# A change to a kernel

A Trainium2 kernel in raw Bass. Each change is traced through the code before it is run; then its result is given, and at the end why.

## The inputs

From the reference program:

~~~python
D_MODEL = 1024
BATCH = 1
SEQ = 256
DEPTH = 1
CHUNK = 64
Q_BLOCK = 128
RMS_EPS = 1e-6
ROPE_THETA = 10000.0
MAX_STREAM_OFFSET_CHUNKS = 512
DA_HEADS = 8
DA_HEAD_DIM = 64
DA_QK_WIDTH = DA_HEADS * 2 * DA_HEAD_DIM
DA_V_DIM = 2 * DA_HEAD_DIM
DA_V_WIDTH = DA_HEADS * DA_V_DIM
MLA_HEADS = 8
MLA_Q_RANK = 384
MLA_KV_RANK = 256
MLA_NOPE_DIM = 128
MLA_ROPE_DIM = 64
MLA_V_DIM = 128
MLA_QK_DIM = MLA_NOPE_DIM + MLA_ROPE_DIM
MLA_V_WIDTH = MLA_HEADS * MLA_V_DIM
IN_SPLITS = (DA_QK_WIDTH, DA_QK_WIDTH, DA_V_WIDTH, MLA_Q_RANK, MLA_KV_RANK, MLA_ROPE_DIM,
             D_MODEL, D_MODEL)
IN_COLS = sum(IN_SPLITS)
D_FF = ((8 * D_MODEL // 3 + 255) // 256) * 256
RET_HEADS = 8
RET_QK_DIM = 64
RET_V_DIM = 128
DSA_HEADS = 8
DSA_HEAD_DIM = 64
DSA_KV_LATENT = 128
IDX_HEADS = 8
IDX_DIM = 64
IDX_TOPK = 256
N_BUCKETS = 32
MAX_DISTANCE = 128
N_GROUPS = 4
EXPERTS_PER_GROUP = 4
N_EXPERTS = N_GROUPS * EXPERTS_PER_GROUP
EXPERT_FF = 256
EXPERT_TOPK = 2
MOE_BLOCK = 4096
def setup_inputs(seed=0):
    out = dict(first_inputs(seed))
    for name, value in second_inputs(seed + 1).items():
        if name != "x":
            out[name + "_2"] = value
    return out
def setup_inputs(seed=0):
    import zlib
    import numpy as np
    out = dict(_drawn_inputs(seed))
    spreads = {}
    factors = {'q_a_norm': 6.802,
     'kv_a_norm': 4.676,
     'b_ada_2': 8.0,
     'norm_mix_g_2': 5.597,
     'ret_gn_g_2': 8.0,
     'dsa_kv_norm_g_2': 8.0,
     'rel_bias_2': 6.849,
     'b_gate_2': 8.0,
     'norm_ffn_g_2': 5.275,
     'b_group_router_2': 8.0,
     'b_expert_router_2': 8.0}
    for name, (base, spread) in spreads.items():
        noise = np.random.default_rng([zlib.crc32(name.encode()), seed]).standard_normal(out[name].shape)
        drawn = base * np.exp(spread * noise) if base else spread * noise
        out[name] = __import__('jax').numpy.asarray(drawn.astype(out[name].dtype))
    for name, factor in factors.items():
        out[name] = (out[name] * factor).astype(out[name].dtype)
    return out
~~~

## The kernel

This version passes the check below. Parts that the changes do not touch are left out, as marked.

~~~python
from contextlib import ExitStack
import numpy as np
import concourse.bass as bass
from concourse import mybir
F32 = mybir.dt.float32
F32R = mybir.dt.float32r
I32 = mybir.dt.int32
ALU = mybir.AluOpType
ACT = mybir.ActivationFunctionType
AX = mybir.AxisListType
P = 128
D = 1024
S = 256
NT = S // P
DK = D // P
CHUNK = 64
HEADS = 8
W = 512
UK = 2
UW = UK * W
NSLOT = 4
LEAD = 3
# ... lines 23 to 25 left out
GN_EPS = 1e-5
# ... lines 27 to 30 left out
C_W = QR + KVR + ROPE
QKV_W = 3 * D
DFF = 2816
EW = 256
N_FFN = DFF // EW
# ... lines 36 to 44 stand in the diff
SC_W = P + S
# ... lines 46 to 63 stand in the diff
EARLY_AFTER = (36, 37, 38, 49, 52, 56, 57, 59, 62, 63, 64, 65, 66, 67, 68, 69)
EARLY_HEADS = 5
C_ID, C_DIST, C_COS2, C_SIN2, C_FREQ, C_W4, C_W16, C_END = 0, 128, 512, 576, 640, 672, 676, 692
# ... lines 67 to 104 left out
def plan_blocks():
    order = [(f"in{n}", DK, "act") for n in (0, 1, 2, 3, 6, 7, 4, 5)]
# ... lines 107 to 116 left out
    blocks, number, unit, count = {}, 0, 0, {"act": 0, "dve": 0}
    names = []
    for name, nk, engine in order:
# ... lines 120 to 123 left out
        units = -(-nk // UK)
# ... lines 125 to 130 left out
def plan_turns():
    order = [(f"x1.{g}", "dve") for g in range(4)]
# ... lines 133 to 154 left out
    order += [(f"x2.{g}", "dve") for g in range(4)]
# ... lines 156 to 165 stand in the diff
            order.append((f"dsp{h - 1}", "act"))
# ... lines 167 to 174 left out
    for number, (name, engine) in enumerate(order):
# ... lines 176 to 179 left out
BLOCKS, BLOCK_NAMES, N_UNITS = plan_blocks()
TURNS, TURN_NAMES = plan_turns()
# ... lines 182 to 185 left out
PAIR_W = MLA_QK + NOPE
# ... lines 187 to 247 left out
class Counted:
    def __init__(self, engine, done):
        self.engine, self.done, self.n = engine, done, 0
    def __call__(self, instruction):
        self.mark(instruction)
        self.wait()
    def mark(self, instruction):
        self.n += 1
        instruction.then_inc(self.done, 1)
    def wait(self):
        self.engine.wait_ge(self.done, self.n)
def two_blocks(nc, ins, consts, one_hot_d, small_d, lambda_d, router_d, rel_rows, out):
    ctx = ExitStack()
    with ctx:
        homes = {}
        def sb(name, shape, dt=F32):
            homes[name] = -(-nc.sbuf_base // 32) * 32
            return ctx.enter_context(nc.sbuf_tensor(name, shape, dt))
        def rounded(home, shape):
            return nc.alloc_sbuf_tensor_at(f"{home}_r", shape, F32R, offset=homes[home])
        def psum(name, shape):
# ... lines 269 to 274 stand in the diff
        x = sb("x", [P, NT, D])
        a_hi = sb("a_hi", [P, DK, S], F32R)
# ... lines 277 to 306 stand in the diff
        arena_r = rounded("arena", [P, N_ARENA])
        probs_r = rounded("probs", [P, 3, S])
        lin = psum("lin", [P, 4, W])
        turn = psum("turn", [P, 2, W])
        sco = psum("sco", [P, 2, W])
        ident = cst[:, C_ID:C_ID + P]
        def carve(at, *dims):
            n = int(np.prod(dims))
            v = arena[:, at:at + n]
            if len(dims) == 2:
                v = v.rearrange("p (a b) -> p a b", b=dims[1])
            return v, at + n
# ... lines 319 to 321 left out
        lat, at3 = carve(at2, NT, C_W)
# ... lines 323 to 331 left out
        q_roped = [lat[:, t, 0:W] for t in range(NT)]
# ... lines 333 to 339 stand in the diff
        assert max(at4, bt3) <= N_ARENA
        dv = zz[:, :, DQ:DQ + 2 * 64]
# ... lines 342 to 347 left out
        xn_lo, xn_hi = (arena_r[:, 2 * a * D:2 * (a + 1) * D].rearrange("p (t n) -> p t n", t=NT) for a in range(2))
# ... lines 349 to 355 stand in the diff
        extra = probs[:, 1, :, :].rearrange("p a n -> p (a n)")
        member, chosen = arena[:, 5224:5240], arena[:, 5240:5248]
# ... lines 358 to 385 left out
        def lo_tiles(u, n=1):
            if u < U_MOE:
                return w_lo[:, u % NSLOT:u % NSLOT + n, :]
# ... lines 389 to 395 stand in the diff
        side_bank = {f"gather{k}": b[:, 0:n_small * P] for k, b in enumerate(
# ... lines 397 to 403 left out
        def st(name, a=0, n=None):
            at, size = cols[name]
            return stat[:, at + a:at + (size if n is None else a + n)]
        jobs = {}
        at, n_act, n_dve = ss_at, 0, 0
# ... lines 409 to 423 left out
        def rstd(name, t):
            if name not in jobs:
                name, t = f"{name}.{t}", 0
            at = jobs[name][1] + jobs[name][4] + t
            return stat[:, at:at + 1]
# ... lines 429 to 434 stand in the diff
        freed = {"act": sem("turn_bank_freed_by_act"), "dve": sem("turn_bank_freed_by_dve")}
# ... lines 436 to 441 left out
        bias_in = sem("b_ada_landed")
# ... lines 443 to 458 left out
        ret_scaled = sem("retention_rows_scaled")
        ret_done = sem("retention_rows_ready")
        tanh_ready = sem("gates_tanh_ready")
        sq_act = sem("squares_by_act")
        var_dve = sem("variances_by_dve")
# ... lines 464 to 473 left out
        lat_ready = sem("normalised_latents_ready")
        roped_qk = sem("rotations_by_pool_ready")
# ... lines 476 to 484 left out
        ret_scored = sem("retention_scores_ready")
        decay = sem("retention_decays_ready")
        decayed = sem("decayed_scores_ready")
        idx_scored = sem("index_scores_ready")
        relud = sem("index_scores_rectified")
        idx_acc = sem("index_scores_summed")
        bv_in = sem("relative_rows_stored")
        bv_copied = sem("relative_rows_repeated")
        rel_in = sem("relative_tiles_landed")
        bm_ready = sem("biased_mask_ready")
        mask_ready = sem("selection_ready")
# ... lines 496 to 578 left out
        def _(sp):
# ... lines 580 to 719 left out
            for name in BLOCK_NAMES[BLOCK_NAMES.index("in6"):BLOCK_NAMES.index("pb1") + 1]:
                _, u0, units, _, _ = BLOCKS[name]
# ... lines 722 to 747 left out
            sp.wait_ge(evac["dve"], BLOCKS["gt3"][4])
# ... lines 749 to 764 left out
        def rotate(engine, step, temp, v, cos, sin, nsin, groups, out=None):
# ... lines 766 to 775 left out
        def _(pool):
            step = Counted(pool, pool_step)
            step(pool.memset(st("neg_half"), -0.5))
            pool.memset(ones[:, :], 1.0).then_inc(mod_clear, 1)
# ... lines 780 to 787 stand in the diff
            with nc.allow_non_contiguous_dma(reason="a column a K tile, a position a partition"):
                pool.dma_start(pos_i[:, :], ins["positions"].rearrange("a (t p) -> p (a t)", p=P))\
# ... lines 790 to 793 left out
            pool.dma_start(router[:, :, :], router_d.rearrange("(k p) n -> p k n", p=P)).then_inc(consts_in, 16)
            pool.dma_start(probs[:, 1, 0, 0:S], bass.AP(lambda_d.tensor, 0, [[0, P], [1, S]])).then_inc(consts_in, 16)
            pool.dma_start(small[:, :], bass.AP(small_d.tensor, 0, [[0, P], [1, SM_END]])).then_inc(consts_in, 16)
# ... lines 797 to 802 stand in the diff
                number, at, width, eps, n, n_act, n_dve, tokens = jobs[name]
                source = stat[:, at:at + tokens]
                if name.startswith("ret"):
                    pool.wait_ge(var_dve, n_dve)
# ... lines 807 to 818 left out
            def norm_jobs(first, last):
                for name in JOB_NAMES[JOB_NAMES.index(first):JOB_NAMES.index(last) + 1]:
                    norm_job(name)
# ... lines 822 to 826 left out
            for n in range(4):
                pool.wait_ge(evac["act"], n + 1)
# ... lines 829 to 834 left out
            pool.nop().then_inc(roped_qk, 1)
# ... lines 836 to 838 left out
            pool.wait_ge(freed["act"], TURNS["bv"][2])
            pool.dma_start(bass.AP(rel_rows.tensor, 0, [[REL_W, HEADS], [1, REL_W]]), probs_t[0:HEADS, 1, :])\
                .then_inc(bv_in, 16)
            def ada_early(n):
# ... lines 843 to 848 stand in the diff
                    pool.wait_ge(early_scaled, n - EARLY_HEADS + 1)
# ... lines 850 to 863 left out
            for n in range(EARLY_HEADS, 2 * DK):
# ... lines 865 to 870 stand in the diff
                    .then_inc(wo_mean, 1)
            norm_jobs("x2.0", "x2.1")
# ... lines 873 to 884 left out
            for n in range(2):
                pool.wait_ge(evac["act"], BLOCKS["jn0"][4] + n)
                for t in range(NT):
                    rotate(pool, step, tmp, zz[:, t, n * W:(n + 1) * W].rearrange("p (g a n) -> p g a n", g=8, a=2),
# ... lines 889 to 895 stand in the diff
                tiles = bass.AP(rel_rows.tensor, a * 4 * REL_W + P - 1,
                                [[rel_row - 1, P], [REL_W, 4], [1, S]])
                pool.dma_start(zz[:, a, 0:4 * S].rearrange("p (h n) -> p h n", h=4), tiles).then_inc(rel_in, 16)
            def biased_mask(h):
                if h >= 2:
                    pool.wait_ge(copied, h - 1)
                b = probs[:, h % 2, 1, :]
# ... lines 903 to 917 stand in the diff
            pool.dma_start(extra[:, 0:X_END], consts[:, C_END:C_END + X_END]).then_inc(extra_in, 16)
            for t in range(NT):
                pool.wait_ge(sq_act, jobs["v.0"][5] - 2 + t + 1)
                pool.tensor_scalar(ss(f"v.{t}", 0), ss(f"v.{t}", 0), 1.0 / D, EPS, ALU.mult, ALU.add)\
                    .then_inc(v_mean, 1)
            def last_mean(t):
                pool.wait_ge(sq_act, jobs[f"fin.{t}"][5] - 1)
# ... lines 925 to 936 left out
        def _(act):
# ... lines 938 to 964 left out
            def split_to(n):
                while split_at[0] < min(n, N_UNITS):
                    split(split_at[0])
                    split_at[0] += 1
            def fill(n, until=None):
                end = unit_at[0] + n if until is None else BLOCKS[until][1] + BLOCKS[until][2]
                while unit_at[0] < end:
                    split_to(unit_at[0] + LEAD + 1)
                    unit_at[0] += 1
                    for name in BLOCK_NAMES:
                        if BLOCKS[name][1] + BLOCKS[name][2] == unit_at[0]:
                            if BLOCKS[name][3] == "act":
                                evacuate(name)
                        if name in ("gt0", "gt1", "gt2") and sum(BLOCKS[name][1:3]) + 2 == unit_at[0]:
                            gate_tanh(name)
# ... lines 980 to 986 left out
            def evacuate(name):
                number, u0, units, _, _ = BLOCKS[name]
# ... lines 989 to 998 left out
                if name in TURNED_HEADS:
                    for j in range(2):
                        h = 4 * n + 2 * j
                        if kind == "uq":
                            dst = q_t[:, h:h + 2, :].rearrange("p h n -> p (h n)")
# ... lines 1004 to 1062 left out
            def bank_of(name):
                return turn[:, TURNS[name][0] % 2, :]
# ... lines 1065 to 1076 left out
            def turned_copy(name, targets):
                act.wait_ge(turned, TURNS[name][0] + 1)
                for dst, src, scale in targets:
                    i = act.activation(dst, src, ACT.Copy, scale=scale)
                i.then_inc(freed["act"], 1)
            def squares(name, sources):
                for a, src in enumerate(sources):
                    if sq_at[0]:
                        act.wait_ge(sq_act, sq_at[0])
                    sq_at[0] += 1
                    junk = act_junk[:, 0:int(np.prod(src.shape[1:]))]
                    if len(src.shape) == 3:
                        junk = junk.rearrange("p (a n) -> p a n", a=src.shape[1])
                    act.activation(junk, src, ACT.Square, accum_out=ss(name, a)).then_inc(sq_act, 1)
# ... lines 1091 to 1157 left out
            def ada_out(n0, n1):
                for n in range(n0, n1):
                    turned_copy(f"ad{n}", [(mod[:, n * W:(n + 1) * W], bank_of(f"ad{n}"), 1.0)])
# ... lines 1161 to 1314 left out
            def u_square(name, n, source):
                act.wait_ge(sq_act, sq_at[0])
                sq_at[0] += 1
                act.activation(act_junk[:, 0:W], source, ACT.Square, accum_out=ss(name, n)).then_inc(sq_act, 1)
            def u_rooted(label, t, number):
# ... lines 1320 to 1322 left out
                act.activation(rstd(label, t), ss(name, 1), ACT.Sqrt, scale=1.0 / D, bias=ss(name, 0)).then_inc(u_root, 1)
# ... lines 1324 to 1340 left out
            act.activation(mod[:, 8 * W:9 * W], lin[:, 2, :], ACT.Copy).then_inc(early_out, 1)
# ... lines 1342 to 1350 left out
            for n in range(2):
# ... lines 1352 to 1394 stand in the diff
                b = bank_of(f"rto{n}")
                for t in range(NT):
                    i = act.activation(zz[:, t, RV + n * P:RV + (n + 1) * P], b[:, P * t:P * t + P], ACT.Identity,
                                       scale=rstd(f"ret{n}", t), bias=ss(f"ret{n}", 2 * t))
# ... lines 1399 to 1417 stand in the diff
                    if i == 0:
# ... lines 1419 to 1439 left out
                act.wait_ge(turned, TURNS[f"dso{h}"][0] + 1)
                act.activation(b_hi[r, h // 2, :], bank_of(f"dso{h}")[r, 0:S], ACT.Copy).then_inc(turn_hi, 1)
# ... lines 1442 to 1593 left out
        def _(dve):
# ... lines 1595 to 1617 left out
            def split_to(n):
                while split_at[0] < min(n, N_UNITS):
                    split(split_at[0])
                    split_at[0] += 1
            def fill(n, until=None):
                end = unit_at[0] + n if until is None else BLOCKS[until][1] + BLOCKS[until][2]
                while unit_at[0] < end:
                    split_to(unit_at[0] + LEAD + 1)
                    unit_at[0] += 1
                    for name in BLOCK_NAMES:
                        if BLOCKS[name][1] + BLOCKS[name][2] == unit_at[0] and BLOCKS[name][3] == "dve":
                            evacuate(name)
# ... lines 1630 to 1716 left out
            def bank_of(name):
                return turn[:, TURNS[name][0] % 2, :]
# ... lines 1719 to 1739 left out
            def wait_norm(name):
                dve.wait_ge(rstd_ready, jobs[name][0] + 1)
# ... lines 1742 to 2048 left out
            u_modulated(1)
            split_to(u_next + 4)
# ... lines 2051 to 2064 stand in the diff
                g = zz[:, t, RG:RG + D]
                step(dve.scalar_tensor_tensor(out=g, in0=tmp.rearrange("p a n -> p (a n)"), scalar=1.0, in1=g,
                                              op0=ALU.add, op1=ALU.mult))
                dve.nop().then_inc(gated_half, 1)
                step(dve.scalar_tensor_tensor(out=g, in0=g, scalar=0.5, in1=rows[:, 1, :], op0=ALU.mult,
                                              op1=ALU.mult))
# ... lines 2071 to 2076 stand in the diff
                    c = slice(0, P) if t == 0 else slice(P, SC_W)
                    w = zz[:, t, IW + i:IW + i + 1]
# ... lines 2079 to 2082 left out
                                                           in1=mix[:, c], op0=ALU.mult, op1=ALU.add))
                step.wait()
# ... lines 2085 to 2092 stand in the diff
            step.wait()
            def top_round(t, r):
# ... lines 2095 to 2100 left out
                if r == TOPK // 8 - 1:
                    i = dve.tensor_scalar(sel_mask[:, c], mix[:, c], TAKEN / 2, NEG, ALU.is_gt, ALU.mult)
                    if t == 0:
# ... lines 2104 to 2141 stand in the diff
                dve.wait_ge(bm_ready, i + 1)
                if i >= 2:
                    dve.wait_ge(turned, TURNS[f"dsp{i - 2}"][0] + 1)
                dve.scalar_tensor_tensor(out=probs[:, h, 0, :], in0=sco[:, h, 0:SC_W], scalar=64 ** -0.5,
                                         in1=probs[:, h, 1, :], op0=ALU.mult, op1=ALU.add).then_inc(copied, 1)
# ... lines 2147 to 2155 stand in the diff
            turned_lo("re.1", a_hi, a_lo, 2, 2)
            split_to(unit_at[0] + LEAD + 1)
# ... lines 2158 to 2162 left out
            for i in range(1, HEADS + 2):
# ... lines 2164 to 2173 left out
                if i >= 2:
# ... lines 2175 to 2181 left out
                    dve.tensor_tensor(b_lo[r, h // 2, :], bank_of(f"dso{h}")[r, 0:S],
                                      b_hi[r, h // 2, :].bitcast(F32), ALU.subtract).then_inc(freed["dve"], 1)
# ... lines 2184 to 2204 left out
            halves = (slice(0, W), slice(W, D))
# ... lines 2206 to 2463 left out
            halves = (slice(0, W), slice(W, D))
# ... lines 2465 to 2472 left out
            for t in range(NT):
# ... lines 2474 to 2477 left out
                dve.reciprocal(rstd("fin", t), rstd("fin", t)).then_inc(fin_inverted, 1)
# ... lines 2479 to 2483 left out
        def _(pe):
# ... lines 2485 to 2490 left out
            def bank_free(name):
                number = BLOCKS[name][0]
                if number >= 2:
                    before = BLOCKS[BLOCK_NAMES[number - 2]]
                    pe.wait_ge(evac[before[3]], before[4])
# ... lines 2496 to 2503 left out
            def column_unit(name, part):
                number, u0, units, _, _ = BLOCKS[name]
# ... lines 2506 to 2508 left out
                for k in range(UK):
                    kt = part * UK + k
# ... lines 2511 to 2517 stand in the diff
                nk_all = LOADS[name][3]
# ... lines 2519 to 2528 left out
                for h, at in heads:
                    dst = lin[:, 2 * (number % 2) + h // 2, h % 2 * S:(h % 2 + 1) * S]
# ... lines 2531 to 2534 left out
            def product_unit(name, part, shift=0, first=None, tokens=(0, 1)):
# ... lines 2536 to 2543 left out
                number, u0, units, _, _ = BLOCKS[name]
# ... lines 2545 to 2562 left out
            def unit_operands(name, part):
                number, u0, units, _, _ = BLOCKS[name]
# ... lines 2565 to 2634 left out
            def fill(n, until=None):
                end = unit_at[0] + n if until is None else BLOCKS[until][1] + BLOCKS[until][2]
                while unit_at[0] < end:
                    for name in BLOCK_NAMES:
                        _, u0, units, _, _ = BLOCKS[name]
                        if u0 <= unit_at[0] < u0 + units:
                            if unit_at[0] == u0:
                                bank_free(name)
                            product_unit(name, unit_at[0] - u0)
                    unit_at[0] += 1
# ... lines 2645 to 2657 left out
            def turn_bank(name):
                number = TURNS[name][0]
                assert number == turn_at[0], (name, number, turn_at[0])
                turn_at[0] += 1
                if number >= 2:
                    _, engine, count = TURNS[TURN_NAMES[number - 2]]
                    pe.wait_ge(freed[engine], count)
                return turn[:, number % 2, :]
            def turn_all(name, sources):
                b = turn_bank(name)
                at = 0
                for src in sources:
                    n, m = src.shape[-1], src.shape[0]
                    i = pe.transpose(b[0:n, at:at + m], src, ident[0:m, 0:m])
                    at += m
                i.then_inc(turned, 1)
# ... lines 2674 to 2695 left out
            def weigh(name, p, v, width):
                b = turn_bank(name)
                pe.matmul(b[:, 0:width], p[:, 0:P], v[0], start=True, stop=True)
                pe.matmul(b[:, width:2 * width], p[:, P:2 * P], v[0], start=True, stop=False)
                pe.matmul(b[:, width:2 * width], p[:, 2 * P:3 * P], v[1], start=False, stop=True).then_inc(turned, 1)
# ... lines 2701 to 2711 left out
            def ada_sums(n0, n1):
                pe.wait_ge(ada_done, DK * ((n1 + 1) // 2))
                for n in range(n0, n1):
                    pe.matmul(turn_bank(f"ad{n}"), ones[:, :].broadcast_to([P, P]), mod[:, n * W:(n + 1) * W],
                              start=True, stop=True).then_inc(turned, 1)
# ... lines 2717 to 2947 left out
            def banks_free(last):
                for engine in ("act", "dve"):
                    done = [BLOCKS[n][4] for n in BLOCK_NAMES if BLOCKS[n][3] == engine
                            and BLOCKS[n][1] <= BLOCKS[last][1]]
                    pe.wait_ge(evac[engine], max(done))
                    pe.wait_ge(freed[engine], max(TURNS[n][2] for n in TURN_NAMES[:turn_at[0] - 2]
# ... lines 2954 to 2967 left out
            turn_u(1)
# ... lines 2969 to 2998 stand in the diff
                halves = [slice(64 * a, 64 * a + 64) for a in range(2)]
                for a, r in enumerate(halves):
                    pe.matmul(sco[:, a, 0:P], idq_t[r, g, 0:P], idk_t[r, 0:P], start=True, stop=True)
                for a, r in enumerate(halves):
# ... lines 3003 to 3028 stand in the diff
                halves = [slice(64 * a, 64 * a + 64) for a in range(2)]
                for a, r in enumerate(halves):
                    pe.matmul(sco[:, a, 0:P], idq_t[r, 4 + i // 2, 0:P], idk_t[r, S:S + P], start=True, stop=True)
                for a, r in enumerate(halves):
                    pe.matmul(sco[:, a, P:SC_W], idq_t[r, 4 + i // 2, P:S], idk_t[r, S:2 * S], start=True, stop=True)\
                      .then_inc(scored, 1)
            def turn_kept(g):
                pe.wait_ge(ret_done, 2 * g + 2)
# ... lines 3037 to 3041 left out
            def kept_rest(part):
                pairs_freed(f"re.{part}")
# ... lines 3044 to 3050 stand in the diff
            bank_free("ro0")
            kept_high(0)
            for i in range(1, HEADS + 2):
# ... lines 3054 to 3075 left out
                if i >= 2:
                    h = i - 2
                    pe.wait_ge(freed["act"], TURNS[f"dsp{h}"][2])
# ... lines 3079 to 3409 left out
~~~

## The check

Each version is built for the chip and then run in the instruction-level simulator with its race detector on. The run must end, and the outputs must be finite and agree with the reference within bounds. A version can fail by a data race, a semaphore race, a deadlock, NaN or inf, wrong values, a read of memory that it has not written, or a refusal by the build. The simulator fills memory that was never written with NaN and refuses most reads of bytes that still belong to an earlier tile.

## Change 1, to the kernel above

~~~diff
--- before.py
+++ after.py
@@ -36,9 +36,10 @@
 N_EXP = 16
 GROUPS, PER_GROUP = 4, 4
 IN2_W = 4296
+Z_W = 4304
 RQ, RK, RV, RG, DQ, DKV, IQ, IK, IW = 0, 512, 1024, 2048, 3072, 3584, 3712, 4224, 4288
 TOPK = 64
-N_ARENA = 14736
+N_ARENA = 14752
 N_STAT = 300
 BUCKETS = 32
 REL_W = 384
@@ -46,18 +47,22 @@
 TWO_PI_PARTS = (6.28125, 0.0019350051879882812, 3.01991598819e-07)
 ROUND = 12582912.0
 SM_DA, SM_CQ, SM_CKV, SM_LT, SM_B, SM_END = 0, 128, 512, 768, 896, 916
+LATENT_AFTER = 4
 JOBS = [("x1", D, EPS, 2, 2), ("cq", QR, EPS, 2, 2), ("ckv", KVR, EPS, 2, 2)]
 JOBS += [(f"da{n}", 2 * DA_HD, EPS, 2, 2) for n in range(HEADS)]
 JOBS += [("wo.0", D, EPS, 2, 1), ("wo.1", D, EPS, 2, 1), ("x2.0", D, EPS, 1, 1), ("x2.1", D, EPS, 1, 1)]
 JOBS += [("ffn.0", D, EPS, 2, 1), ("u.0", D, EPS, 2, 1), ("ffn.1", D, EPS, 2, 1), ("u.1", D, EPS, 2, 1)]
+JOBS += [(f"ret{n}", 1, GN_EPS, 4, 2) for n in range(LATENT_AFTER)]
 JOBS += [("lt", P, EPS, 2, 2)]
-JOBS += [(f"ret{n}", 1, GN_EPS, 4, 2) for n in range(HEADS)]
+JOBS += [(f"ret{n}", 1, GN_EPS, 4, 2) for n in range(LATENT_AFTER, HEADS)]
 JOBS += [("v.0", D, EPS, 2, 1), ("v.1", D, EPS, 2, 1), ("fin.0", D, EPS, 2, 1), ("fin.1", D, EPS, 2, 1)]
 JOB_NAMES = [j[0] for j in JOBS]
 DA_FILL = [(1, 1, 1)] * 6 + [(0, 1, 1)] * 3 + [(0, 1, 0)]
 MLA_FILL = [0] + [1] * 9
 IDX_FILL = [1, 2, 1, 0]
-RET_FILL = [1] * 9
+RET_FILL = [0, 1, 1, 2, 2, 1, 1, 1, 1]
+TOP_FILL = [1] * 8
+SUMS_AT = (1, 3, 5)
 DSA_FILL = [2, 1, 1, 1, 1, 1, 1, 1, 1, 0]
 ROTATED_AT = (3, 9)
 KEY_ROTATED_AT = (2, 4)
@@ -156,10 +161,9 @@
     order += [(f"ffn{e}", "dve") for e in range(N_FFN)]
     order += [("ad4", "act"), ("ad5", "act")]
     order += [(f"u.{g}", "dve") for g in range(4)]
-    order += [("rt0", "act"), ("rt1", "act"), ("lt", "act"), ("rt2", "act"), ("lat", "act"), ("rt3", "act")]
-    order += [("dt4", "act")]
+    order += [(f"rt{g}", "act") for g in range(HEADS // 2)]
+    order += [(f"rto{h}", "act") for h in range(HEADS)]
     order += [(f"ad{n}", "act") for n in range(9, 12)]
-    order += [(f"rto{h}", "act") for h in range(HEADS)]
     order += [("re.0", "dve"), ("re.1", "dve"), ("dsp0", "act"), ("re.2", "dve"), ("re.3", "dve")]
     for h in range(2, HEADS + 2):
         if h <= HEADS:
@@ -269,6 +273,14 @@
             return ctx.enter_context(nc.psum_tensor(name, shape, F32))
         def sem(name):
             return ctx.enter_context(nc.semaphore(name))
+        c_col = sb("c_col", [P, DK])
+        ones = sb("ones", [P, 1])
+        gain_col = sb("gain_col", [P, DK])
+        pos_i = sb("pos_i", [P, NT], I32)
+        bases = sb("bases", [P, 4], I32)
+        rel_bias = sb("rel_bias", [BUCKETS, HEADS])
+        stat = sb("stat", [P, N_STAT])
+        kv_up = sb("kv_up", [P, P])
         raw = sb("raw", [P, NSLOT, UW])
         w_hi = sb("w_hi", [P, NSLOT, UW], F32R)
         w_lo = sb("w_lo", [P, NSLOT, UW], F32R)
@@ -277,30 +289,22 @@
         a_lo = sb("a_lo", [P, DK, S], F32R)
         b_hi = sb("b_hi", [P, 5, S], F32R)
         b_lo = sb("b_lo", [P, 5, S], F32R)
-        c_col = sb("c_col", [P, DK])
-        ones = sb("ones", [P, 1])
-        gain_col = sb("gain_col", [P, DK])
         mod = sb("mod", [P, 6 * D])
         rows = sb("rows", [P, 4, D])
-        cst = sb("cst", [P, C_END])
-        small = sb("small", [P, SM_END])
+        arena = sb("arena", [P, N_ARENA])
         probs = sb("probs", [P, 2, 2, SC_W])
         mix = sb("mix", [P, SC_W])
         probs_t = sb("probs_t", [P, 2, SC_W])
-        router = sb("router", [P, DK, 20])
+        idk_t = sb("idk_t", [P, 2 * S])
+        act_junk = idk_t[:, :].bitcast(mybir.dt.bfloat16)
+        tmp = sb("tmp", [P, 2, W])
         router_parts = sb("router_parts", [P, DK, 40], F32R)
         router_hi, router_lo = router_parts[:, :, 0:20], router_parts[:, :, 20:40]
+        trig = sb("trig", [P, 4, NT, 32])
+        router = sb("router", [P, DK, 20])
+        cst = sb("cst", [P, C_END])
+        small = sb("small", [P, SM_END])
         fold = sb("fold", [40, 20])
-        trig = sb("trig", [P, 4, NT, 32])
-        stat = sb("stat", [P, N_STAT])
-        rel_bias = sb("rel_bias", [BUCKETS, HEADS])
-        kv_up = sb("kv_up", [P, P])
-        idk_t = sb("idk_t", [P, 2 * S])
-        act_junk = idk_t[:, :].bitcast(mybir.dt.bfloat16)
-        pos_i = sb("pos_i", [P, NT], I32)
-        bases = sb("bases", [P, 4], I32)
-        tmp = sb("tmp", [P, 2, W])
-        arena = sb("arena", [P, N_ARENA])
         raw_r = rounded("raw", [P, NSLOT, UW])
         rows_r = rounded("rows", [P, 4, D])
         mod_r = rounded("mod", [P, 4, D])
@@ -333,7 +337,7 @@
         k_roped = [lat[:, t, W:W + 2 * ROPE] for t in range(NT)]
         qr_t = [va[0][:, g * S:(g + 1) * S] for g in range(HEADS // 2)]
         gate1 = mod[:, 2 * D:6 * D].rearrange("p (t n) -> p t n", t=NT)
-        zz, bt1 = carve(0, NT, IN2_W)
+        zz, bt1 = carve(0, NT, Z_W)
         rt_t, bt2 = carve(bt1, 4, 2 * S)
         gate2, bt3 = carve(bt2, NT, 2 * D)
         idq_t = mod[:, 0:2 * D].rearrange("p (g n) -> p g n", g=8)
@@ -349,7 +353,7 @@
         y_hi, y_lo = (arena_r[:, (2 + a) * D:(3 + a) * D] for a in range(2))
         xc_hi, xc_lo = (arena_r[:, 5632 + a * DK * SP_W:5632 + (a + 1) * DK * SP_W]
                         .rearrange("p (k n) -> p k n", k=DK) for a in range(2))
-        first_hi = [arena_r[:, 8592:8592 + 2 * D].rearrange("p (s n) -> p s n", s=2),
+        first_hi = [arena_r[:, 8608:8608 + 2 * D].rearrange("p (s n) -> p s n", s=2),
                     arena_r[:, 5632:5632 + 2 * 1936].rearrange("p (s n) -> p s n", s=2)[:, :, 0:D]]
         place = arena_r[:, 13824:13824 + NT * SP_W].rearrange("p (t n) -> p t n", t=NT)
         spread = probs_r[:, 0:n_small, :]
@@ -389,7 +393,7 @@
             return slots(u, n, raw_r, rows_r, mod_r, arena_r[:, 11776:13824].rearrange("p (s n) -> p s n", s=2),
                          [arena_r[:, at:at + 2 * UW].rearrange("p (s n) -> p s n", s=2) for at in (9728, 0)])
         def columns_bank(number, g):
-            return lin[:, 2 * (number % 2) + g, 0:S] if g < 2 else sco[:, g - 2, 0:S]
+            return lin[:, 2 * (number % 2) + g // 2, g % 2 * S:(g % 2 + 1) * S]
         act_s, _ = carve(4096, NT, EW)
         hid, _ = carve(4608, NT, EW)
         y_bank = [[lin[:, 2, :], lin[:, 3, :]], [sco[:, 0, :], sco[:, 1, :]]]
@@ -429,6 +433,8 @@
         landed = [sem(f"unit_landed{s}") for s in range(N_RAW)]
         hi_ready = sem("unit_hi_ready")
         lo_ready = sem("unit_lo_ready")
+        latent_turned = sem("latent_steps_in_score_banks")
+        latent_copied = sem("latent_steps_copied")
         used = sem("units_used")
         evac = {"act": sem("blocks_evacuated_by_act"), "dve": sem("blocks_evacuated_by_dve")}
         turned = sem("turn_bank_filled")
@@ -780,8 +786,8 @@
             def clear_rows(n, c):
                 pool.memset(mod[:, c], 0.0).then_inc(mod_clear, 1)
                 pool.wait_ge(mod_clear, n)
+            def bias_row(c):
                 pool.dma_start(mod[0:1, c], ins["b_ada_2"][:, c]).then_inc(bias_in, 16)
-                pool.wait_ge(bias_in, 16 * (n - 1))
             clear_rows(2, slice(0, 2 * D))
             pool.wait_ge(hi_ready, 2)
             pool.dma_start(cst[:, P:C_END], consts[:, P:C_END]).then_inc(tables_in, 16)
@@ -797,6 +803,7 @@
             pool.dma_start(rel_bias[:, :], ins["rel_bias_2"]).then_inc(consts_in, 16)
             pool.dma_start(probs_t[0:BUCKETS, 0, :], one_hot_d).then_inc(one_hot_in, 16)
             pool.dma_start(kv_up[:, :], ins["w_dsa_kv_up_2"][0]).then_inc(consts_in, 16)
+            bias_row(slice(0, 2 * D))
             def ada_source(k, c):
                 return ins["w_ada_2"][0, k * P:(k + 1) * P, c]
             def norm_job(name):
@@ -843,6 +850,7 @@
                 k, half = n % DK, n // DK
                 if n == 0:
                     pool.wait_ge(silu_c, 1)
+                    pool.wait_ge(bias_in, 16)
                 if n < EARLY_HEADS:
                     pool.wait_ge(early_in[n % 3], 16 * (n // 3 + 1))
                 else:
@@ -865,6 +873,8 @@
                 ada_early(n)
             pool.wait_ge(turned, TURNS["mg.3"][0] + 1)
             clear_rows(3, slice(2 * D, 6 * D))
+            bias_row(slice(2 * D, 6 * D))
+            pool.wait_ge(bias_in, 32)
             for t in range(NT):
                 pool.wait_ge(sq_act, jobs["wo.0"][5] - 2 + t + 1)
                 pool.tensor_scalar(ss(f"wo.{t}", 0), ss(f"wo.{t}", 0), 1.0 / D, EPS, ALU.mult, ALU.add)\
@@ -889,7 +899,6 @@
                            cst[:, C_COS2 + 32 * t:C_COS2 + 32 * t + 32], cst[:, C_SIN2 + 32 * t:C_SIN2 + 32 * t + 32],
                            trig[:, 3, t, :], 8)
             pool.nop().then_inc(roped_qk, 1)
-            norm_jobs("lt", "lt")
             pool.wait_ge(turned, TURNS["rt3"][0] + 1)
             pool.wait_ge(bv_copied, 32)
             for a in range(2):
@@ -903,15 +912,15 @@
                 pool.tensor_tensor(b[:, 0:P], rel_b[h][:, P:S], sel_mask[:, 0:P], ALU.add)
                 pool.tensor_tensor(b[:, P:SC_W], rel_b[h], sel_mask[:, P:SC_W], ALU.add).then_inc(bm_ready, 1)
             for n in range(HEADS):
-                if n == HEADS - 2:
-                    pool.wait_ge(mask_ready, 1)
-                    pool.wait_ge(rel_in, 32)
-                    biased_mask(0)
+                if n == LATENT_AFTER:
+                    norm_job("lt")
                 norm_job(f"ret{n}")
                 at = jobs[f"ret{n}"][1]
                 pool.tensor_tensor(stat[:, at:at + 4:2], stat[:, at:at + 4:2], stat[:, at + 4:at + 6], ALU.mult)\
                     .then_inc(mean_ready, 1)
-            for h in range(1, HEADS):
+            pool.wait_ge(mask_ready, 1)
+            pool.wait_ge(rel_in, 32)
+            for h in range(HEADS):
                 biased_mask(h)
             pool.wait_ge(copied, HEADS)
             pool.wait_ge(turned, TURNS["dsp7"][0] + 1)
@@ -1352,43 +1361,21 @@
                 act.activation(mod[:, (6 + n) * W:(7 + n) * W], lin[:, n, :], ACT.Copy).then_inc(early_out, 1)
             rows_hi("u", 1)
             block_loop("jn0", 3, zz)
-            fill(0, "jn8")
-            act.wait_ge(evac["act"], BLOCKS["jn8"][4])
-            squares("lt", [zz[:, t, DKV:DKV + P] for t in range(NT)])
-            fill(1)
-            for g in range(2):
-                turned_copy(f"rt{g}", [(rt_t[:, g, :], bank_of(f"rt{g}"), 1.0)])
-            fill(1)
-            turned_copy("lt", [(idk_t[:, 0:S], bank_of("lt")[:, 0:S], 1.0)])
-            turned_copy("rt2", [(rt_t[:, 2, :], bank_of("rt2"), 1.0)])
-            fill(1)
-            b = bank_of("lat")[:, 0:S].rearrange("p (t n) -> p t n", t=NT)
-            turned_copy("lat", [(zz[:, :, DKV:DKV + 64], b[:, :, 0:64], 1.0),
-                                (zz[:, :, DKV + 64:DKV + 128], b[:, :, 0:64], 1.0),
-                                (probs_t[:, :, 0:64], zz[:, :, IK:IK + 64], 1.0),
-                                (probs_t[:, :, 64:128], zz[:, :, IK:IK + 64], 1.0),
-                                (dv[:, :, 0:64], b[:, :, 64:128], 1.0),
-                                (dv[:, :, 64:128], b[:, :, 64:128], 1.0)])
-            turned_copy("rt3", [(rt_t[:, 3, :], bank_of("rt3"), 1.0)])
-            fill(0, "jn7")
-            turned_copy("dt4", [(idk_t[:, :], bank_of("dt4"), 1.0)])
-            fill(1)
             def gate_rows(t):
                 if t:
                     act.wait_ge(gated_half, t)
                 act.activation(tmp.rearrange("p a n -> p (a n)"), zz[:, t, RG:RG + D], ACT.Tanh, scale=0.5)\
                    .then_inc(tanh_ready, 1)
-            for i in range(HEADS):
-                act.wait_ge(idx_scored, i + 1)
-                if i >= 2:
-                    act.wait_ge(idx_acc, i - 1)
-                act.activation(probs[:, i % 2, 0, :], sco[:, i % 2, 0:SC_W], ACT.Relu).then_inc(relud, 1)
-                if i % 2:
-                    fill(IDX_FILL[i // 2])
-                if i in (1, 3):
-                    gate_rows(i // 2)
-                if i in (1, 3, 5):
-                    ada_out(9 + i // 2, 10 + i // 2)
+            fill(1)
+            for g in range(2):
+                turned_copy(f"rt{g}", [(rt_t[:, g, :], bank_of(f"rt{g}"), 1.0)])
+            act.wait_ge(roped_qk, 2)
+            act.wait_ge(evac["act"], BLOCKS["jn5"][4])
+            gate_rows(0)
+            fill(1)
+            for g in range(2, 4):
+                turned_copy(f"rt{g}", [(rt_t[:, g, :], bank_of(f"rt{g}"), 1.0)])
+            gate_rows(1)
             def ret_scale(n):
                 act.wait_ge(mean_ready, n + 1)
                 act.wait_ge(turned, TURNS[f"rto{n}"][0] + 1)
@@ -1399,19 +1386,51 @@
                 i.then_inc(freed["act"], 1)
                 act.wait_ge(freed["act"], TURNS[f"rto{n}"][2])
                 act.nop().then_inc(ret_scaled, 1)
+            def latent_copy(i, targets):
+                act.wait_ge(latent_turned, i + 1)
+                for dst, src in targets:
+                    e = act.activation(dst, src, ACT.Copy)
+                e.then_inc(latent_copied, 1)
             for i in range(HEADS + 2):
                 if i < HEADS:
-                    if i < 2:
-                        act.wait_ge(idx_acc, HEADS)
-                    else:
+                    if i >= 2:
                         act.wait_ge(decayed, i - 1)
                     g = float(np.log(np.float32(1.0 - 2.0 ** (-5.0 - i))))
                     act.activation(probs[:, i % 2, 0, :], cst[:, C_DIST:C_DIST + SC_W], ACT.Exp, scale=g)\
                         .then_inc(decay, 1)
+                if i == HEADS:
+                    latent_copy(0, [(idk_t[:, 0:S], sco[:, 0, 0:S])])
+                if i == HEADS + 1:
+                    b = sco[:, 1, 0:S].rearrange("p (t n) -> p t n", t=NT)
+                    latent_copy(1, [(zz[:, :, DKV:DKV + 64], b[:, :, 0:64]),
+                                    (zz[:, :, DKV + 64:DKV + 128], b[:, :, 0:64]),
+                                    (probs_t[:, :, 0:64], zz[:, :, IK:IK + 64]),
+                                    (probs_t[:, :, 64:128], zz[:, :, IK:IK + 64]),
+                                    (dv[:, :, 0:64], b[:, :, 64:128]),
+                                    (dv[:, :, 64:128], b[:, :, 64:128])])
                 if i <= HEADS:
                     fill(RET_FILL[i])
+                if unit_at[0] == sum(BLOCKS["jn8"][1:3]) and i <= HEADS:
+                    act.wait_ge(evac["act"], BLOCKS["jn8"][4])
+                    squares("lt", [zz[:, t, DKV:DKV + P] for t in range(NT)])
                 if i >= 2:
                     ret_scale(i - 2)
+            fill(1)
+            latent_copy(2, [(idk_t[:, :], sco[:, 0, :])])
+            fill(1)
+            act.wait_ge(decayed, HEADS)
+            for i in range(HEADS):
+                act.wait_ge(idx_scored, i + 1)
+                if i >= 2:
+                    act.wait_ge(idx_acc, i - 1)
+                act.activation(probs[:, i % 2, 0, :], sco[:, i % 2, 0:SC_W], ACT.Relu).then_inc(relud, 1)
+                if i % 2:
+                    fill(IDX_FILL[i // 2])
+            for n, units in enumerate(TOP_FILL):
+                fill(units)
+                if n in SUMS_AT:
+                    k = 9 + SUMS_AT.index(n)
+                    ada_out(k, k + 1)
             for i in range(HEADS + 2):
                 if i < 2:
                     turned_hi(f"re.{i}", a_hi, 2 * i, 2)
@@ -2051,14 +2070,6 @@
             dve.nop().then_inc(rows_used, 1)
             rows_lo("u", 1)
             block_loop("jn0", 3)
-            fill(0, "jn8")
-            fill(1)
-            wait_norm("lt")
-            for t in range(NT):
-                dve.scalar_tensor_tensor(out=zz[:, t, DKV:DKV + P], in0=zz[:, t, DKV:DKV + P], scalar=rstd("lt", t),
-                                         in1=small[:, SM_LT:SM_LT + P], op0=ALU.mult, op1=ALU.mult)\
-                   .then_inc(lat_ready, 1)
-            fill(0, "jn7")
             def gate_rows(t):
                 dve.wait_ge(tanh_ready, t + 1)
                 dve.wait_ge(pool_rows_in[1], 16)
@@ -2071,6 +2082,51 @@
                 if t == 1:
                     dve.nop().then_inc(rows_used, 1)
             fill(1)
+            gate_rows(0)
+            fill(1)
+            gate_rows(1)
+            def ret_out(n):
+                dve.wait_ge(ret_scaled, n + 1)
+                v = zz[:, :, RV + n * P:RV + (n + 1) * P]
+                dve.tensor_tensor(v, v, zz[:, :, RG + n * P:RG + (n + 1) * P], ALU.mult).then_inc(ret_done, 1)
+            def ret_stats(n):
+                dve.wait_ge(turned, TURNS[f"rto{n}"][0] + 1)
+                b = bank_of(f"rto{n}")
+                if n:
+                    dve.wait_ge(var_dve, n)
+                for t in range(NT):
+                    step.mark(dve.bn_stats(st("bn", 6 * t, 6), b[:, P * t:P * t + P]))
+                step.wait()
+                at = jobs[f"ret{n}"][1]
+                for t in range(NT):
+                    j = dve.bn_aggr(stat[:, at + 2 * t:at + 2 * t + 2], st("bn", 6 * t, 6))
+                j.then_inc(var_dve, 1)
+            def latent_rows():
+                wait_norm("lt")
+                for t in range(NT):
+                    dve.scalar_tensor_tensor(out=zz[:, t, DKV:DKV + P], in0=zz[:, t, DKV:DKV + P],
+                                             scalar=rstd("lt", t), in1=small[:, SM_LT:SM_LT + P], op0=ALU.mult,
+                                             op1=ALU.mult).then_inc(lat_ready, 1)
+            for i in range(HEADS):
+                dve.wait_ge(ret_scored, i + 1)
+                dve.wait_ge(decay, i + 1)
+                dve.scalar_tensor_tensor(out=probs_t[:, i % 2, :], in0=sco[:, i % 2, 0:SC_W],
+                                         scalar=64 ** -0.5, in1=probs[:, i % 2, 0, :], op0=ALU.mult,
+                                         op1=ALU.mult).then_inc(decayed, 1)
+                if i == HEADS - 2:
+                    latent_rows()
+                fill(1)
+                if i >= 1:
+                    ret_stats(i - 1)
+                fill(RET_FILL[i + 1] - 1)
+                if i >= 3:
+                    ret_out(i - 3)
+            fill(1)
+            ret_stats(HEADS - 1)
+            ret_out(HEADS - 3)
+            fill(1)
+            for n in range(HEADS - 2, HEADS):
+                ret_out(n)
             for i in range(HEADS):
                 dve.wait_ge(relud, i + 1)
                 for t in range(NT):
@@ -2085,8 +2141,6 @@
                 dve.nop().then_inc(idx_acc, 1)
                 if i % 2:
                     fill(IDX_FILL[i // 2])
-                if i in (1, 5):
-                    gate_rows(i // 4)
             step(dve.tensor_scalar(mix[:, :], mix[:, :], (64 ** -0.5) * (HEADS ** -0.5), None, ALU.mult))
             for c in (CHUNK, P + P + CHUNK):
                 step.mark(dve.memset(mix[0:CHUNK, c:c + CHUNK], NEG))
@@ -2104,38 +2158,10 @@
                         step(i)
                     else:
                         i.then_inc(mask_ready, 1)
-            dve.wait_ge(turned, TURNS["dt4"][0] + 1)
-            def ret_out(n):
-                dve.wait_ge(ret_scaled, n + 1)
-                v = zz[:, :, RV + n * P:RV + (n + 1) * P]
-                dve.tensor_tensor(v, v, zz[:, :, RG + n * P:RG + (n + 1) * P], ALU.mult).then_inc(ret_done, 1)
-            def ret_stats(n):
-                dve.wait_ge(turned, TURNS[f"rto{n}"][0] + 1)
-                b = bank_of(f"rto{n}")
-                if n:
-                    dve.wait_ge(var_dve, n)
-                for t in range(NT):
-                    step.mark(dve.bn_stats(st("bn", 6 * t, 6), b[:, P * t:P * t + P]))
-                step.wait()
-                at = jobs[f"ret{n}"][1]
-                for t in range(NT):
-                    j = dve.bn_aggr(stat[:, at + 2 * t:at + 2 * t + 2], st("bn", 6 * t, 6))
-                j.then_inc(var_dve, 1)
-            for i in range(HEADS):
-                dve.wait_ge(ret_scored, i + 1)
-                dve.wait_ge(decay, i + 1)
-                dve.scalar_tensor_tensor(out=probs_t[:, i % 2, :], in0=sco[:, i % 2, 0:SC_W],
-                                         scalar=64 ** -0.5, in1=probs[:, i % 2, 0, :], op0=ALU.mult,
-                                         op1=ALU.mult).then_inc(decayed, 1)
+            for i, units in enumerate(TOP_FILL):
                 for a in (2 * i, 2 * i + 1):
                     top_round(a // (TOPK // 8), a % (TOPK // 8))
-                split_to(unit_at[0] + LEAD + RET_FILL[i])
-                if i >= 1:
-                    ret_stats(i - 1)
-                fill(RET_FILL[i])
-                if i >= 3:
-                    ret_out(i - 3)
-            ret_stats(HEADS - 1)
+                fill(units)
             def biased(i):
                 n, h = 2 * HEADS + i, i % 2
                 dve.wait_ge(scored, n + 1)
@@ -2147,9 +2173,6 @@
                 dve.wait_ge(copied, i + 1)
                 maxima(n, 1, probs[:, h, 0:1, :])
             biased(0)
-            fill(RET_FILL[HEADS])
-            for n in range(HEADS - 3, HEADS):
-                ret_out(n)
             turned_lo("re.0", a_hi, a_lo, 0, 2)
             rows_normalised(2 * HEADS)
             biased(1)
@@ -2511,7 +2534,7 @@
                     for g in range(4):
                         c = slice(g * P, (g + 1) * P)
                         i = three(columns_bank(number, g), wh[:, k, c], wl[:, k, c], a_hi[:, kt, :], a_lo[:, kt, :],
-                                  kt == 0, kt == DK - 1)
+                                  kt == 0 and g % 2 == 0, kt == DK - 1 and g % 2 == 1)
                 i.then_inc(used, 1)
             def head_unit(name, part):
                 number, u0, units, _, _ = BLOCKS[name]
@@ -2969,30 +2992,57 @@
             early_sum(1, 7)
             pe.wait_ge(early_out, 1)
             block_loop("jn0", 3, "u")
-            fill(0, "jn8")
             def turn_r(g):
                 turn_all(f"rt{g}", [col(zz[:, t, c:c + W], g) for c in (RQ, RK) for t in range(NT)])
-            fill(1)
             pe.wait_ge(roped_qk, 2)
             turn_r(0)
             turn_r(1)
             fill(1)
-            pe.wait_ge(lat_ready, 3 * NT)
-            turn_all("lt", [zz[:, t, DKV:DKV + P] for t in range(NT)])
             turn_r(2)
+            turn_r(3)
             fill(1)
-            pe.wait_ge(freed["act"], TURNS["lt"][2])
-            b = turn_bank("lat")
-            for t in range(NT):
-                m = pe.matmul(b[:, t * P:(t + 1) * P], idk_t[:, t * P:(t + 1) * P], kv_up[:, :], start=True, stop=True)
-            m.then_inc(turned, 1)
-            turn_r(3)
-            fill(0, "jn7")
-            pe.wait_ge(freed["act"], TURNS["lat"][2])
-            turn_all("dt4", [probs_t[:, t, 0:P] for t in range(NT)] + [zz[:, t, DKV:DKV + P] for t in range(NT)])
+            def retention_scores(i):
+                pe.wait_ge(freed["act"], TURNS[f"rt{i // 2}"][2])
+                halves = [slice(64 * a, 64 * a + 64) for a in range(2)]
+                q, k = rt_t[:, i // 2, 0:S], rt_t[:, i // 2, S:2 * S]
+                for a, r in enumerate(halves):
+                    pe.matmul(sco[:, a, 0:S], k[r, 0:P], q[r, 0:S], start=True, stop=True)
+                for a, r in enumerate(halves):
+                    pe.matmul(sco[:, a, S:SC_W], k[r, P:S], q[r, P:S], start=True, stop=True).then_inc(ret_scored, 1)
+            def latent_step(i):
+                pe.wait_ge(decayed, HEADS if i == 1 else HEADS - 1)
+                if i:
+                    pe.wait_ge(latent_copied, i)
+                else:
+                    pe.wait_ge(lat_ready, 3 * NT)
+                b = sco[:, i % 2, :]
+                if i == 0:
+                    for t in range(NT):
+                        m = pe.transpose(b[:, t * P:(t + 1) * P], zz[:, t, DKV:DKV + P], ident)
+                elif i == 1:
+                    for t in range(NT):
+                        m = pe.matmul(b[:, t * P:(t + 1) * P], idk_t[:, t * P:(t + 1) * P], kv_up[:, :], start=True,
+                                      stop=True)
+                else:
+                    for n, src in enumerate([probs_t[:, t, 0:P] for t in range(NT)]
+                                            + [zz[:, t, DKV:DKV + P] for t in range(NT)]):
+                        m = pe.transpose(b[:, n * P:(n + 1) * P], src, ident)
+                m.then_inc(latent_turned, 1)
+            retention_scores(0)
+            for i in range(1, HEADS + 1):
+                fill(RET_FILL[i])
+                h = i - 1
+                pe.wait_ge(decayed, i)
+                weigh(f"rto{h}", probs_t[:, h % 2, :], [zz[:, t, RV + h * P:RV + (h + 1) * P] for t in range(NT)], P)
+                if i % 2 == 0 and i < HEADS:
+                    retention_scores(i)
+                if i >= HEADS - 1:
+                    latent_step(i - HEADS + 1)
+            fill(1)
+            latent_step(2)
             fill(1)
             pe.wait_ge(evac["act"], BLOCKS["jn7"][4])
-            pe.wait_ge(freed["act"], TURNS["dt4"][2])
+            pe.wait_ge(latent_copied, 3)
             for g in range(HEADS // 2):
                 if g:
                     pe.wait_ge(relud, 2 * g)
@@ -3003,26 +3053,6 @@
                     pe.matmul(sco[:, a, P:SC_W], idq_t[r, g, P:S], idk_t[r, 0:S], start=True, stop=True)\
                       .then_inc(idx_scored, 1)
                 fill(IDX_FILL[g])
-                if g < 3:
-                    ada_sums(9 + g, 10 + g)
-            def retention_scores(i):
-                pe.wait_ge(freed["act"], TURNS[f"rt{i // 2}"][2])
-                halves = [slice(64 * a, 64 * a + 64) for a in range(2)]
-                q, k = rt_t[:, i // 2, 0:S], rt_t[:, i // 2, S:2 * S]
-                for a, r in enumerate(halves):
-                    pe.matmul(sco[:, a, 0:S], k[r, 0:P], q[r, 0:S], start=True, stop=True)
-                for a, r in enumerate(halves):
-                    pe.matmul(sco[:, a, S:SC_W], k[r, P:S], q[r, P:S], start=True, stop=True).then_inc(ret_scored, 1)
-            fill(RET_FILL[0])
-            pe.wait_ge(relud, HEADS)
-            retention_scores(0)
-            for i in range(1, HEADS + 1):
-                fill(RET_FILL[i])
-                h = i - 1
-                pe.wait_ge(decayed, i)
-                weigh(f"rto{h}", probs_t[:, h % 2, :], [zz[:, t, RV + h * P:RV + (h + 1) * P] for t in range(NT)], P)
-                if i % 2 == 0 and i < HEADS:
-                    retention_scores(i)
             def sparse_scores(i):
                 if i:
                     pe.wait_ge(copied, i)
@@ -3044,7 +3074,14 @@
                 for t in range(NT):
                     unit_rest("ro0", part, t)
                 unit_at[0] += 1
-            sparse_scores(0)
+            for n, units in enumerate(TOP_FILL):
+                if n == len(TOP_FILL) - 1:
+                    pe.wait_ge(relud, HEADS)
+                    sparse_scores(0)
+                fill(units)
+                if n in SUMS_AT:
+                    k = 9 + SUMS_AT.index(n)
+                    ada_sums(k, k + 1)
             fill(DSA_FILL[0])
             turn_kept(0)
             turn_kept(1)
~~~

### Trace

1. Hunks in order.
- Constants: `Z_W = 4304`, `N_ARENA = 14752`; JOBS puts "lt" between ret3 and ret4; new RET_FILL, TOP_FILL, SUMS_AT.
- Turns: lt, lat and dt4 leave; order is now rt0..3, rto0..7, ad9..11, re.0.
- SBUF allocations reordered. `zz` widened, `first_hi[0]` moved to 8608.
- `columns_bank` packs four groups into two `lin` banks, no longer `sco`; start/stop flags follow.
- Semaphores `latent_turned`, `latent_copied` added.
- Pool: bias DMA split from clear; norm "lt" inside the ret loop; all masks after it.
- Act, DVE, PE: retention first, three latent steps in `sco`, then index scores, then top-k with ad9..11.

2. Arena: 2*4304 = 8608; `rt_t` 4*512 ends at 10656; `gate2` 2*2048 ends at 14752 = N_ARENA. `first_hi[0]` spans 8608..10656. Inside.

3. SBUF bytes: small leading tensors 6*32 + stat 1216 + kv_up 512 = 1920; raw, w_hi, w_lo 49152 (51072); x, a_hi, a_lo 24576 (75648); b_hi, b_lo 10240 (85888); mod 24576 (110464); rows 16384 (126848); arena 59008 (185856); probs 6144, mix 1536, probs_t 3072, idk_t 2048, tmp 4096 (202752); router_parts 1280, trig 1024, router 640, cst 2784, small 3680, fold 96 (212256). The Trainium skill's SBUF page gives about 208 KiB. It fits with about 600 to spare; the growth is 64 bytes.

4. Does packing two column groups in one bank lose sums? At kt=0, g=0 starts and clears the 2 KiB bank's bits; g=1 has start False, finds bits clear, overwrites. g=2, g=3 repeat this in the next bank. Later kt accumulate on disjoint columns. The Trainium skill's PSUM page allows exactly this idiom. Banks `2*(number%2)+g//2` are the ones `bank_free` guards through number-2. Closed.

5. Unit counts. PE: 1+1, RET_FILL[1..8] = 1+1+2+2+1+1+1+1 = 10, 1+1, IDX 4, TOP 8: 26. Act: 2, RET_FILL[0..8] = 10, 2, 4, 8: 26. DVE: 2, eight trips of 1+(RET_FILL[i+1]-1) = 10, 2, 4, 8: 26. The old sequence was (units to jn8) + 4 + 1 + 4 + 9, so jn8 ends 8 units after block_loop if totals match.

6. Is `unit_at[0] == sum(BLOCKS["jn8"][1:3])` ever met on Act? After trips 0..4 the count is 2, 3, 4, 6, 8. It is met at i=4, once, before `ret_scale(2)`. The lt squares are therefore issued before `ret_scale(4)` at i=6, which needs Pool past "lt". Eight units are two blocks, jn7 one more, and 28 units before ro0 leave four for the gates of `gate2`; so jn0..jn5 fit inside block_loop, and Act's wait on jn5 can be met. The block order itself is left out.

7. Does Pool's order match numbers? Loop: ret0..3, lt, ret4..7, as in JOBS. DVE `latent_rows` at i=6 waits lt; `ret_stats(3)` ran at i=4, the squares at Act i=4. No cycle.

8. Retention loop, head h. PE trip h+1 waits `decayed >= h+1`, weighs into a bank freed by `ret_scale(h-2)`, Act trip h. That needs DVE `ret_stats(h-2)` in trip h-1, after one unit that PE issued in its trip h. First trip: `retention_scores(0)` raises ret_scored to 2, serving heads 0 and 1. Middle: trip 4 of PE waits decayed 4, weighs head 3, then scores 4 and 5. Last: trip 8 weighs head 7. DVE's write of `probs_t[:, i%2]` waits on scores issued after weigh(i-2). TensorE matmuls complete in order, so that read is finished.

9. Do latent steps collide in `sco`? Step 0 (PE i=7) waits decayed 7 and lat_ready 6; it writes bank 0, whose last reader was head 6. Head 7 is in bank 1. Step 1 waits decayed 8 and latent_copied 1; it writes bank 1 and reads `idk_t` filled by copy 0. Step 2 waits latent_copied 2 and rewrites bank 0, already copied. Index scores wait `latent_copied, 3`.

10. Cycle between latent steps and fills? Act at i=8 waits latent_turned 1 having filled 11 units; PE reaches step 0 after 2+9 = 11. Act at i=9 waits 2 after 12 units; PE has 12. `latent_copy(2)` comes after 13 on both sides. Each copy precedes the PE step waiting on it. Closed.

11. Does `latent_copy(1)` overwrite `probs_t` while head 7 is weighed? `latent_turned` 2 is on a matmul issued after weigh rto7, hence that weigh is complete. `zz` DKV was read by step 0 before it. `dv` lies in the DQ columns, which a column block does not fill. IK comes from jn8, whose evacuation Act waited for. `idk_t` aliases `act_junk`: the last squares finished before Pool's lt, on which Act's later `mean_ready` wait depends.

12. `tmp` is Pool's rotation temporary and Act's tanh target. Is that ordered? Act now has `act.wait_ge(roped_qk, 2)` before `gate_rows(0)`, and `gated_half` protects the second tanh. DVE's `pool_rows_in[1]` wait has its DMA in left-out lines.

13. `probs` halves: decays 0 and 1 lost the wait on idx_acc, but index work now follows; `act.wait_ge(decayed, HEADS)` guards the first Relu. Head 2 onward waits `decayed, i-1`. Retention's first write to `sco` waits only on freed rt0 and rt1 and on what precedes them on PE; Act signalled rt0 after its block_loop evacuations. Any DVE share of those is in left-out lines.

14. `zz` RV for weigh rto0: `decayed` follows `decay`, which Act issues after waiting evac jn5; a cumulative count covers jn2 and jn3 if they come before.

15. Turns: PE uses rt0..3, rto0..7, then `ada_sums` at n=1, 3, 5, as planned, so the assert in `turn_bank` holds. Act drains in the same order. ad11 needs ad9 freed, which Act does at n=1.

16. Mask: sixteen rounds run two per TOP trip, the last incrementing `mask_ready`; Pool then writes all masks. `sparse_scores(0)` waits relud 8, so both banks are drained; `biased(0)` waits scored and bm_ready. No cycle: the rounds need nothing from Pool's mask.

17. Bias: the memset is awaited before `bias_row`; `pool.wait_ge(bias_in, 16)` precedes the first add and 32 the second half. Pool's order keeps these counts exact.

18. Weighing: no certain fault appears. The riskiest access is the reuse of `sco` and `probs_t` by latent steps inside retention, closed by `pe.wait_ge(decayed, HEADS if i == 1 else HEADS - 1)` and the `latent_copied` chain. What remains is a possible race in left-out lines around the first `sco` write or the rows load. The forecast is a pass.

Verdict before the run: it passes the check (chance of passing: 76 in 100).

### Result

The version deadlocked.

~~~text
DeadlockException: Deadlock detected!
simulate(): machine quiescent with 45 timeline(s) still parked — deadlock:
  core 0 I-1322: parked on SemWait { wait: SyncWait { sync_type: semaphore, id: 162, ant_name: Some("variances_by_dve"), wait_mode: sem_ge_imm, wait_value: Some(8), wait_reg: None }, receive_overhead_ns: 35 }
  core 0 I-2541: parked on SemWait { wait: SyncWait { sync_type: semaphore, id: 157, ant_name: Some("scaled_means_ready"), wait_mode: sem_ge_imm, wait_value: Some(8), wait_reg: None }, receive_overhead_ns: 4 }
  core 0 I-4157: parked on SemWait { wait: SyncWait { sync_type: semaphore, id: 116, ant_name: Some("unit_hi_ready"), wait_mode: sem_ge_imm, wait_value: Some(188), wait_reg: None }, receive_overhead_ns: 7 }
  core 0 I-525: parked on SemWait { wait: SyncWait { sync_type: semaphore, id: 117, ant_name: Some("unit_lo_ready"), wait_mode: sem_ge_imm, wait_value: Some(188), wait_reg: None }, receive_overhead_ns: 0 }
  core 0 I-7718: parked on SemWait { wait: SyncWait { sync_type: semaphore, id: 119, ant_name: Some("latent_steps_copied"), wait_mode: sem_ge_imm, wait_value: Some(3), wait_reg: None }, receive_overhead_ns: 29 }
[cut]
~~~

## Trying a fix

The message is cut, and its semaphore names identify the waits. Pool lacks `variances_by_dve` 8, from `ret_stats(7)`. Act, in `ret_scale(7)`, lacks `scaled_means_ready` 8. A wait for `unit_hi_ready` 188 is likely DVE splitting a unit. PE stands at `latent_copied` 3.

Let U units precede these phases. Before `ret_scale(7)` Act has filled 2 + 10 units, so with LEAD = 3 it has split U + 15. DVE also has 12, but the change put `fill(1)` before `ret_stats(HEADS - 1)`; its thirteenth unit needs U + 16 split, which is 188 if U = 172. Act splits that unit only after `ret_scale(7)`, which needs Pool and hence `ret_stats(7)`: a cycle.

A repair can let the last statistics precede the thirteenth unit. Earlier heads are safe, since Act's next trip fills first; only the last has no further RET_FILL entry. Swapping the two DVE lines keeps every unit count.

~~~diff
--- before.py
+++ after.py
@@ -2122,6 +2122,6 @@
                 if i >= 3:
                     ret_out(i - 3)
+            ret_stats(HEADS - 1)
             fill(1)
-            ret_stats(HEADS - 1)
             ret_out(HEADS - 3)
             fill(1)
~~~

`ret_stats(7)` now needs only the turn of rto7, which PE issues after twelve units; DVE has already split U + 15, and the bank is freed by `ret_scale(5)`. Pool and Act then finish head 7, and Act splits the thirteenth unit's lead for DVE. Counts and space do not change. Recounting the index and TOP trips shows no further cycle, but they have not yet run, so a race or wrong values there, or in left-out lines, remain possible. Chance of passing: 77 in 100.

The patched version passed the check.

The run confirms that the swap cures the deadlock without undoing the change and that later phases pass in the simulator; it was not run on a chip. No wait was added. DVE gives up its thirteenth fill step, which splits up to U + 16, ahead of the last statistics. The forecast's "needs only the turn of rto7" omits `dve.wait_ge(var_dve, n)`, met by DVE's own earlier heads. By printed order, moving Act's first `fill(1)` after the loop to before `ret_scale(7)`, untested, should also serve. The bodies of `split` are left out, so that the wait for 188 is DVE's, on Act's split, rests on the message and on the patch that passed.

## Why change 1 failed

The deciding rule comes from code and message: each engine's stream stops at an unmet wait, so work placed behind it cannot supply another engine. Before the change `ret_stats(HEADS - 1)` stood directly after DVE's loop, with no fill between. A chip would hang too; the Trainium skill's page on hangs lists an unsatisfiable set of semaphore waits.

The trace in hindsight. Step 10 went wrong at "Closed." Its counts hold, but it compared only Act and PE and passed over `ret_scale(7)`, which stands between Act's unit 12 and unit 13.

Step 8 is also incomplete. Its relation, `ret_stats(h-2)` "in trip h-1" of DVE, ends with h=8. For h=9 DVE has no trip 8; `ret_stats(7)` sits after the loop behind a `fill(1)`. The step's last trip followed PE only.

Step 5 matched totals, 26 on each engine, which says nothing about where a wait falls between two fills. Step 7's "No cycle" covered only the "lt" job. Step 18 is wrong as a result: what remained was not only a possible race in left-out lines, but this deadlock, whose order of fills and statistics is printed.

Writing both tails side by side would have shown it.

To carry over. When work that engines supply to one another is moved, such as these fills, compare at every cross-engine wait what each has already supplied, lead included, and above all in the peeled steps after each loop. Equal totals do not exclude a cycle.
